# Hymba block: short convolutions, gated delta rule, output projection, final norm

A Trainium2 kernel in Tile, and a series of changes to it. Each change is traced through the code, then its result is given.

The kernel projects the input with split F32R matmuls into `pj` PSUM tiles, and `post` turns every projected piece into a generator (`a_tile`, `b_tile`, `z_tile`) that waits in the queue `convs`. For each of 24 fronts (8 heads, 3 pieces) `dn_front` builds the decay matrices and stores them in DRAM buffers, `inverse` inverts 32 by 32 blocks on GpSimd for two fronts at a time, and `dn_back` completes the inverse and carries the delta-rule state. `pump` interleaves these generators with the matmuls by an estimated clock, so the code order of their instructions is fixed while the kernel is traced. Tile orders accesses to the same tile or DRAM buffer by that code order; DVE runs in program order throughout, and SP does so during the `net` phase. The last part multiplies by `w_out`, adds the residual and normalises.

## The inputs

The reference program's inputs, by name, type and shape:

~~~text
x_prompt: float32 [1, 1024, 2048]
x_sample: float32 [1, 64, 2048]
state_conv_a: float32 [1, 1, 2, 1024]
state_conv_qkv: float32 [1, 1, 3, 3072]
state_delta: float32 [1, 1, 8, 128, 128]
meta_tokens: float32 [16, 2048]
norm_w: float32 [1, 2048]
w_in: float32 [1, 2048, 8208]
conv_a_w: float32 [1, 3, 1024]
conv_qkv_w: float32 [1, 4, 3072]
a_log: float32 [1, 8]
dt_bias: float32 [1, 8]
o_norm_w: float32 [1, 128]
w_out: float32 [1, 2048, 2048]
final_norm_w: float32 [2048]
~~~

## The kernel

This version passes the check below. Parts that the changes do not touch are left out, as marked.

~~~python
from collections import deque
from contextlib import ExitStack
import concourse.bass as bass
import concourse.tile as tile
from concourse import mybir
from concourse._compat import with_exitstack
F32 = mybir.dt.float32
F32R = mybir.dt.float32r
BF16 = mybir.dt.bfloat16
I32 = mybir.dt.int32
AF = mybir.ActivationFunctionType
ALU = mybir.AluOpType
PSUM = bass.MemoryType.PSUM
DRAM = bass.MemoryType.DRAM
P = 128
D = 2048
NK = D // P
NM = 16
NS = 64
NP_ = 1024
NH = 8
NCH = 9
NG = 3 * NH
EPS = 1e-6
BIG = 1e4
PIECES = ((0, 336), (336, 384), (720, 384))
PW = 384
KQ, QQ, VQ, ZQ = 0, 1, 2, 3
AB, AC, AX, AZ = 0, 1, 2, 3
# ... lines 30 to 33 left out
K_CW, K_CA, K_SQ, K_SA, K_NW, K_OW, K_AL, K_DT = 0, 96, 120, 192, 208, 224, 225, 233
NKP = 241
class Timed:
    def __init__(self, eng, clk, key, fixed, per):
        self._e, self._c, self._k, self._f, self._p = eng, clk, key, fixed, per
    def __getattr__(self, name):
        fn = getattr(self._e, name)
        def call(out, *a, **k):
            n = 1
            for d in out.shape[1:]:
                n *= d
            c = self._c
            c[self._k] = max(c[self._k], c["pe"]) + self._f + n * self._p
            return fn(out, *a, **k)
        return call
@with_exitstack
def hymba_kernel(ctx: ExitStack, tc: tile.TileContext, hT, x_prompt, x_sample, w_in, w_ba, w_out, cst1, cst2, par,
                 s_delta, fnw, y_p, y_s, o_ca, o_cq, o_dp, o_ds):
    nc = tc.nc
    clk = {"pe": 0.0, "dve": 0.0, "act": 0.0}
    V = Timed(nc.vector, clk, "dve", 0.09, 0.00104)
    S = Timed(nc.scalar, clk, "act", 0.2, 0.00083)
    G, T, Q = nc.gpsimd, nc.tensor, nc.sync
    def mm(out, lhsT, rhs, start, stop):
        n = 1
        for d in rhs.shape[1:]:
            n *= d
        if lhsT.dtype == F32R:
            clk["pe"] += max(n / 2400 + 0.003, 0.107)
        else:
            clk["pe"] += 4 * max(n, lhsT.shape[1]) / 2400
        T.matmul(out, lhsT, rhs, start=start, stop=stop)
    def tr(out, in_, idn):
        clk["pe"] += 0.105
        T.transpose(out, in_, idn)
    dram = ctx.enter_context(tc.tile_pool(name="dram", bufs=1, space=DRAM))
    scr = [[[dram.tile([P, PW], F32, tag=f"s{h}{w}{p}", name=f"scr{h}{w}{p}") for p in range(3)] for w in range(4)]
           for h in range(NH)]
    yscr = [[dram.tile([P, PW], F32, tag=f"y{t}{p}", name=f"yscr{t}{p}") for p in range(3)] for t in range(16)]
    gscr = dram.tile([NH * NCH, P], F32, tag="gscr", name="gscr")
    e_in, e_out = ([dram.tile([1, 61952], F32, tag=f"{n}{i}", name=f"{n}{i}") for i in range(6)]
                   for n in ("e_in", "e_out"))
    knd, atd, qsd = ([dram.tile([P, 3, P], F32, tag=f"{n}{i}", name=f"{n}{i}") for i in range(NG)]
                     for n in ("knd", "atd", "qsd"))
    btd = [dram.tile([64, 3, 64], F32, tag=f"btd{i}", name=f"btd{i}") for i in range(NG)]
    kmd = [dram.tile([P, P], F32, tag=f"kmd{i}", name=f"kmd{i}") for i in range(NH)]
    def strided(t, dims):
        return bass.AP(t.tensor, t.offset, dims)
    def whole(t):
        return strided(t, [[416, P], [4448, 3], [1, P]])
    def blocks(t):
        return strided(t, [[4448, 12], [416, 32], [1, 32]])
    cpool = ctx.enter_context(tc.tile_pool(name="cpool", bufs=1))
    big = ctx.enter_context(tc.tile_pool(name="big", bufs=4))
    wpool = ctx.enter_context(tc.tile_pool(name="wpool", bufs=2))
    pj = ctx.enter_context(tc.tile_pool(name="pj", bufs=4, space=PSUM))
    mix = ctx.enter_context(ExitStack())
    cv = mix.enter_context(tc.tile_pool(name="cv", bufs=2))
    def const(shape, name, dt=F32):
        return cpool.tile(shape, dt, tag=name, name=name)
    pk = const([P, NKP], "pk")
    Q.dma_start(pk, par)
    cst = const([P, NC1], "cst")
    ident = cst[:, C_ID:C_ID + P]
    cah = const([P, 24], "cah")
    owh = const([P, 1], "owh")
    st_q = const([P, 24, 2, 3], "st_q")
# ... lines 101 to 105 left out
    nbeg = const([P, NH, NCH], "nbeg")
    kds = const([P, NH, NCH], "kds")
    kdm = const([P, NH], "kdm")
    egl = const([P, NH, NCH], "egl")
    egs = const([P, NH], "egs")
    def rsqrt(y, t, v):
        V.tensor_scalar(t.bitcast(I32), v.bitcast(I32), 1, None, ALU.logical_shift_right)
        V.tensor_scalar(y.bitcast(I32), t.bitcast(I32), -1, 0x5F3759DF, ALU.mult, ALU.add)
        for _ in range(3):
            V.tensor_tensor(t, y, y, ALU.mult)
            V.scalar_tensor_tensor(t, t, -0.5, v, ALU.mult, ALU.mult)
            V.scalar_tensor_tensor(y, t, 1.5, y, ALU.add, ALU.mult)
    def rsqrt_of(pool, v, n, tag):
        y = pool.tile([P, n], F32, tag=tag + "y", name=tag + "y")
        t = pool.tile([P, n], F32, tag=tag + "t", name=tag + "t")
        rsqrt(y, t, v)
        return y
    big0 = big.tile([P, NK, 672], F32R, tag="big0", name="x0", bufs=1)
    xh, xl = [big0[:, :, 0:336]], [big0[:, :, 336:672]]
    raws = [big.tile([P, NK, PW], F32, tag="big", name=f"raw{p}") for p in (0, 1)]
    def x_tiles(p):
        for o, name in ((xh, "xh"), (xl, "xl")):
            o.append(big.tile([P, NK, PW], F32R, tag="big", name=f"{name}{p}"))
    x_tiles(1)
    convs = deque()
    gens = []
    done = set()
    state, scales, inv_done, pool_free = {}, {}, {}, [0.0]
    running = {}
    def step(it):
        try:
            d = next(it[1])
        except StopIteration:
            return False
        it[0] = max(clk.values()) + (d or 0.0)
        return True
    def pump():
        moved = True
        while moved:
            moved = False
            for k in list(running):
                if running[k][0] <= clk["pe"]:
                    moved = True
                    if not step(running[k]):
                        del running[k]
        while convs and clk["dve"] - clk["pe"] < 0.7:
            if not step(convs[0]):
                convs.popleft()
    def flush_convs():
        while convs:
            if not step(convs[0]):
                convs.popleft()
    class Weights:
        def __init__(self, specs, shape, *places):
            self.specs, self.shape, self.places = specs, shape, places
            self.bufs = [sum(p[2][i] for p in places) for i in range(2)]
            self.ahead = self.bufs[1]
            self.i = self.n_load = self.n_split = 0
            self.raw, self.out = deque(), deque()
        def room(self, i, kind, dt=F32R):
            pool, tag, bufs = self.places[i % len(self.places)]
            return pool.tile(self.shape, dt, tag=tag + kind, name="w" + kind, bufs=bufs[kind != "r"])
        def load(self):
            wr = self.room(self.n_load, "r", F32)
            Q.dma_start(wr, self.specs[self.n_load])
            self.raw.append(wr)
            self.n_load += 1
        def split(self):
            while self.n_load < min(self.n_split + self.bufs[0], len(self.specs)):
                self.load()
            wr = self.raw.popleft()
            wh = self.room(self.n_split, "h")
            S.copy(wh, wr)
            wl = self.room(self.n_split, "l")
            V.tensor_tensor(wl, wr, wh.bitcast(F32), ALU.subtract)
            self.out.append((wh, wl))
            self.n_split += 1
        def get(self):
            while self.n_split < min(self.i + self.ahead, len(self.specs)):
                self.split()
            self.i += 1
            return self.out.popleft()
    halo = {}
    def keep(w, src, i=0):
        t = cv.tile([P, 3], F32, tag=f"halo{w}{i}", name="halo", bufs=1)
        halo[w, i] = t[:, :src.shape[1]]
        V.tensor_copy(halo[w, i], src)
    def cvt(name, tag="raw"):
        return cv.tile([P, 387 if tag == "raw" else PW], F32, tag=tag, name=name,
                       bufs={"raw": 3, "acc": 2, "ac": 3}[tag])
    def taps(out, raw, n, w, width):
        V.tensor_scalar(out[:, :n], raw[:, 0:n], w[:, 0:1], None, ALU.mult)
        V.scalar_tensor_tensor(out[:, :n], raw[:, 1:1 + n], w[:, 1:2], out[:, :n], ALU.mult, ALU.add)
        yield
        for j in range(2, width):
            V.scalar_tensor_tensor(out[:, :n], raw[:, j:j + n], w[:, j:j + 1], out[:, :n], ALU.mult, ALU.add)
    def z_tile(h, p, ps):
        t = cvt("th")
        if p == 0:
            zr = cvt("zr")
            V.tensor_tensor(zr[:, :320], ps[:, 16:336], rs0[:, 16:336], ALU.mult)
            S.activation(t[:, :320], zr[:, :320], AF.Tanh, scale=0.5)
            yield
            o = cvt("zo", "acc")
            V.scalar_tensor_tensor(o[:, 0:64], t[:, 0:64], 1.0, zr[:, 0:64], ALU.add, ALU.mult)
            V.scalar_tensor_tensor(o[:, P:PW], t[:, 64:320], 1.0, zr[:, 64:320], ALU.add, ALU.mult)
            V.memset(o[:, 64:P], 0.0)
        else:
            o = cvt("zo", "acc")
            S.activation(t[:, :PW], ps[:, :PW], AF.Tanh, scale=0.5)
            V.scalar_tensor_tensor(o, t[:, :PW], 1.0, ps[:, :PW], ALU.add, ALU.mult)
        Q.dma_start(scr[h][ZQ][p], o)
        done.add((ZQ, h, p))
        if p:
            yield
    def b_tile(h, w, p, ps):
        t24 = {QQ: 0, KQ: 8, VQ: 16}[w] + h
        raw = cvt("raw")
        if p == 0:
            n = 339
            m0 = 12 if w == QQ else 0
            V.tensor_tensor(raw[:, 86:342], ps[:, 80:336], rs0[:, 80:336], ALU.mult)
            V.tensor_tensor(raw[:, 3:67], ps[:, 16:80], rs0[:, 16:80], ALU.mult)
            V.tensor_tensor(raw[:, 70 + m0:86], ps[:, m0:16], rs0[:, m0:16], ALU.mult)
            V.tensor_copy(raw[:, 0:3], pk[:, K_SQ + 3 * t24:K_SQ + 3 * t24 + 3])
            V.memset(raw[:, 67:70 + m0], 0.0)
            V.tensor_copy(st_q[:, t24, 0, :], raw[:, 64:67])
            keep(w, raw[:, 339:342], h % 2)
        else:
            n = PW
            S.copy(raw[:, 3:387], ps[:, :PW])
            V.tensor_copy(raw[:, 0:3], halo[w, h % 2])
            if p == 2:
                V.tensor_copy(st_q[:, t24, 1, :], raw[:, 384:387])
            else:
                keep(w, raw[:, 384:387], h % 2)
        yield
        acc = cvt("acc", "acc")
        yield from taps(acc, raw, n, pk[:, K_CW + 4 * t24:K_CW + 4 * t24 + 4], 4)
        S.activation(raw[:, :n], acc[:, :n], AF.Tanh, scale=0.5)
        yield
        if p == 0:
            o = cvt("co", "acc")
            for d, s, m in ((0, 0, 64), (64, 67, 16), (P, 83, 256)):
                V.scalar_tensor_tensor(o[:, d:d + m], raw[:, s:s + m], 1.0, acc[:, s:s + m], ALU.add, ALU.mult)
            V.memset(o[:, 80:P], 0.0)
        else:
            o = acc
            V.scalar_tensor_tensor(o, raw[:, :PW], 1.0, acc, ALU.add, ALU.mult)
        Q.dma_start(scr[h][w][p], o)
        done.add((w, h, p))
    apc = {}
    def a_tile(j, w, p, ps):
# ... lines 259 to 304 left out
        else:
            acc = apc.pop(p)
            y = cvt("ya", "raw")
            m = 320 if p == 0 else PW
# ... lines 309 to 319 left out
    def post(kind, i, w, p, ps):
        if kind == "a":
            g = a_tile(i, w, p, ps)
        elif w == ZQ:
            g = z_tile(i, p, ps)
        else:
            g = b_tile(i, w, p, ps)
        it = [0.0, g]
        if step(it):
            convs.append(it)
    TILE0 = {("a", AB): 0, ("a", AC): 8, ("a", AX): 16, ("a", AZ): 24,
             ("b", QQ): 32, ("b", KQ): 40, ("b", VQ): 48, ("b", ZQ): 56}
    SKIP = {("a", AB): 16, ("a", AC): 14, ("a", AX): 14, ("a", AZ): 16,
            ("b", QQ): 12, ("b", KQ): 0, ("b", VQ): 0, ("b", ZQ): 16}
    ALLP = (0, 1, 2)
    AORD = (AC, AX, AZ, AB)
    jobs = [("a", j, w, (p,)) for p in ALLP for j in (0, 1) for w in AORD]
    NFIRST = len(jobs) // 3
# ... lines 338 to 342 left out
    YORD = [k for k in range(NK) if k not in (7, 15)] + [15, 7]
    stream = [None]
    def project(js, first=lambda k: None):
        ps = {}
        for j in js:
            for p in j[3]:
                ps[j[:3] + (p,)] = pj.tile([P, 512], F32, tag="pj", name=f"pj{p}")
# ... lines 350 to 363 left out
    def project_all(n):
        for _ in range(n):
            for key, ps in project([jobs.pop(0)]).items():
                post(*key, ps)
    with ExitStack() as pro:
        xs = pro.enter_context(tc.tile_pool(name="xs", bufs=1))
        pp = pro.enter_context(tc.tile_pool(name="pp", bufs=1, space=PSUM))
        one = xs.tile([P, P], F32, tag="one", name="one")
        V.memset(one, 1.0)
        W = stream[0] = Weights(chunks[:12 * NFIRST], [P, 4, P], (wpool, "w", (2, 2)), (xs, "p", (2, 2)))
        def x_load(o, p, k, n):
            a, m = PIECES[p]
            Q.dma_start(o[:, :, :m], hT[:, k:k + n, a:a + m])
        def x_pair(p, i):
            n = PIECES[p][1]
            if p < 2:
                return raws[p][:, 2 * i:2 * i + 2, :n]
            t = xs.tile([P, 2, PW], F32, tag="xr", name="xr", bufs=3)
            x_load(t, p, 2 * i, 2)
            return t
        def x_square(t, acc, i, eng):
            n = t.shape[2]
            d = acc if i == 0 else xs.tile([P, 2, PW], F32, tag="sq", name="sq", bufs=2)
            if eng is S:
                S.activation(d[:, :, :n], t, AF.Square)
            else:
                eng.tensor_tensor(d[:, :, :n], t, t, ALU.mult)
            if i:
                G.tensor_tensor(acc[:, :, :n], acc[:, :, :n], d[:, :, :n], ALU.add)
        def x_rstd(p, acc, out):
            n = PIECES[p][1]
            ps = pp.tile([P, 512], F32, tag="pp", name="ssx")
# ... lines 396 to 400 left out
            v = xs.tile([P, 3], F32, tag="v", name="v")
# ... lines 402 to 406 left out
            dg = xs.tile([P, 3, P], F32, tag="dg", name="dg")
            V.tensor_tensor(dg, ident[:, None, :].to_broadcast([P, 3, P]), r[:, :, None].to_broadcast([P, 3, P]),
                            ALU.mult)
            yield X_LAG[3]
            ps = pp.tile([P, 512], F32, tag="pp", name="rsx")
# ... lines 412 to 415 left out
        def x_split(p, i, t):
            for j in range(2):
                k, n = 2 * i + j, t.shape[2]
                w = pk[:, K_NW + k:K_NW + k + 1]
                S.activation(xh[p][:, k, :n], t[:, j], AF.Copy, scale=w)
                V.scalar_tensor_tensor(xl[p][:, k, :n], t[:, j], w, xh[p][:, k, :n].bitcast(F32), ALU.mult,
                                       ALU.subtract)
        def x_later(p):
            acc = xs.tile([P, 2, PW], F32, tag="acc", name="sqa")
            ahead = deque()
            for i in range(NK):
                while len(ahead) < (3 if p == 2 else 1) and i + len(ahead) < NK:
                    ahead.append(x_pair(p, (i + len(ahead)) % 8))
                t = ahead.popleft()
# ... lines 430 to 433 left out
                if i == 8:
                    yield X_LAG[1]
                    rsb = xs.tile([P, PW], F32, tag="rsb", name="rsb")
                    yield from x_rstd(p, acc, rsb)
                    yield X_LAG[4]
                    if p == 2:
                        x_tiles(2)
                G.tensor_tensor(t, t, rsb[:, None, :].to_broadcast([P, 2, PW]), ALU.mult)
                yield X_LAG[5]
                x_split(p, i - 8, t)
        X_LAG = (0.1, 2.6, 0.0, 3.4, 0.0, 1.8)
# ... lines 445 to 451 left out
        acc = xs.tile([P, 2, PW], F32, tag="acc", name="sqa")
        split = set()
        def first(kc):
            if kc in split:
                return
            split.add(kc)
            for i in (kc // 2, kc // 2 + 1):
                if i < 3:
                    x_square(x_pair(0, i), acc, i, G)
                x_split(0, i, x_pair(0, i))
        W.ahead = 1
        held = project([jobs.pop(0), jobs.pop(0)], first)
        W.ahead = 4
        for j in range(3, 8):
            x_square(x_pair(0, j), acc, j, S)
        held.update(project([jobs.pop(0)]))
        for _ in x_rstd(0, acc, rs0):
            pass
# ... lines 470 to 472 left out
        def posts(kc):
            if kc == 4:
                for key, ps in held.items():
                    post(*key, ps)
        for key, ps in project([jobs.pop(0)], posts).items():
            post(*key, ps)
        project_all(NFIRST - 4)
        for p in (1, 2):
            while running:
                clk["pe"] += 0.5
                pump()
# ... lines 484 to 487 left out
    with ExitStack() as pro:
        xs = pro.enter_context(tc.tile_pool(name="gate", bufs=1))
        pp = pro.enter_context(tc.tile_pool(name="pg", bufs=2, space=PSUM))
        wb = xs.tile([P, NK, 16], F32, tag="wb", name="wb")
        Q.dma_start(wb, w_ba)
        project_all(1)
        wbs = xs.tile([P, NK, 32], F32R, tag="wbs", name="wbs")
        S.copy(wbs[:, :, 0:16], wb)
        V.tensor_tensor(wbs[:, :, 16:32], wb, wbs[:, :, 0:16].bitcast(F32), ALU.subtract)
        lg = xs.tile([32, NCH * P], F32, tag="lg", name="lg")
        V.memset(lg[:, 80:P], 0.0)
        for p in range(3):
            a, n = PIECES[p]
            ps = pj.tile([P, 512], F32, tag="pj", name="pjb")
# ... lines 502 to 510 left out
        def gate():
            tl = xs.tile([P, NCH, 32], F32, tag="tl", name="tl")
            for c in range(NCH):
                tp = pp.tile([P, P], F32, tag="pp", name="tp")
# ... lines 515 to 517 left out
            def t72(name):
                return xs.tile([P, NH, NCH], F32, tag=name, name=name)
# ... lines 520 to 526 left out
            V.tensor_scalar(nb, th, -0.5, -0.5, ALU.mult, ALU.add)
            V.tensor_tensor(la, la, pk[:, K_DT:K_DT + 8, None].to_broadcast([P, NH, NCH]), ALU.add)
            ab = t72("ab")
            S.activation(ab, la, AF.Abs)
# ... lines 531 to 544 left out
            ea = xs.tile([P, 8], F32, tag="ea", name="ea")
            S.activation(ea, pk[:, K_AL:K_AL + 8], AF.Exp)
            V.tensor_scalar(ea, ea, -1.0, None, ALU.mult)
            g = t72("g")
            V.tensor_tensor(g, po, ea[:, :, None].to_broadcast([P, NH, NCH]), ALU.mult)
            c2 = xs.tile([P, NC2], F32, tag="c2", name="c2")
            Q.dma_start(c2, cst2)
            yield 2.8
            def summed(col, c0, c1):
                o = pp.tile([P, NH, NCH], F32, tag="pp", name="sm")
                mm(o[:, :, c0:c1], c2[:, col:col + P], g[:, :, c0:c1], True, True)
                return o[:, :, c0:c1]
            V.tensor_copy(gc[:, :, 0:1], summed(C_TRI0, 0, 1))
            V.tensor_copy(gc[:, :, 1:], summed(C_TRI, 1, NCH))
            gl, glm = t72("gl"), xs.tile([P, NH, 1], F32, tag="glm", name="glm")
# ... lines 560 to 563 left out
            tp = pp.tile([P, P], F32, tag="pp", name="tp")
            tr(tp[:72, :], gc.rearrange("p h c -> p (h c)"), ident)
            gr = xs.tile([72, P], F32, tag="gr", name="gr")
            V.tensor_copy(gr, tp[:72, :])
            Q.dma_start(gscr, gr)
            yield 0.3
            S.activation(egl, gl, AF.Exp)
            V.tensor_copy(egs, egl[:, :, 0])
            eg = t72("eg")
            S.activation(eg, gc, AF.Exp)
            V.tensor_tensor(nbeg, eg, nb, ALU.mult)
            V.tensor_tensor(gl, gl, gc, ALU.subtract)
            V.tensor_scalar(gl, gl, 0.0, None, ALU.min)
            S.activation(kds, gl, AF.Exp)
            yield 0.3
            V.tensor_scalar(kds[:, :, 0], kds[:, :, 0], cst[:, C_RS:C_RS + 1], None, ALU.mult)
            V.tensor_tensor(glm, glm, gc[:, :, 0:1], ALU.subtract)
            V.tensor_scalar(glm, glm, 0.0, None, ALU.min)
            S.activation(kdm, glm[:, :, 0], AF.Exp)
            V.tensor_scalar(kdm, kdm, cst[:, C_RM:C_RM + 1], None, ALU.mult)
        running["gate"] = [0.0, gate()]
        project_all(1)
        while running:
            clk["pe"] += 0.5
            pump()
    done.add("gate")
    net = ExitStack()
    net.enter_context(tc.manual_schedule(engines={mybir.EngineType.SP}))
    dn = net.enter_context(tc.tile_pool(name="dn", bufs=1))
    pd = net.enter_context(tc.tile_pool(name="pd", bufs=3, space=PSUM))
    po_ = net.enter_context(tc.tile_pool(name="po", bufs=1, space=PSUM))
    def tmp(name, tag, bufs, shape=(P, 3, P)):
        return dn.tile(list(shape), F32, tag=tag, name=name, bufs=bufs)
    def psd(name):
        return pd.tile([P, 4, P], F32, tag="pd", name=name)
    b32 = dn.tile([P, 3, P], F32, tag="b32", name="b32")
    b64 = dn.tile([P, 3, P], F32, tag="b64", name="b64")
    V.memset(b32, 0.0)
    V.memset(b64, 0.0)
    for e in e_out:
        Q.dma_start(whole(e), b32)
    def part(t, r, c, n):
        return bass.AP(t.tensor, t.offset + 416 * r + c, [[416, n], [4448, 3], [1, n]])
    def dn_front(h, p):
        f = 3 * h + p
        kq = tmp("kq", "kq", 1, (P, 3, 2, P))
        for i, w in ((0, KQ), (1, QQ)):
            Q.dma_start(kq[:, :, i, :], scr[h][w][p].rearrange("p (c t) -> p c t", t=P))
        gr = tmp("gr", "gr", 1)
        r0 = h * NCH + 3 * p
        Q.dma_start(gr, gscr[None, r0:r0 + 3, :].to_broadcast([P, 3, P]))
        yield 4.0
        c3 = slice(3 * p, 3 * p + 3)
        ss = dn.tile([P, 6], F32, tag="ss", name="ss", bufs=2)
        jk = dn.tile([P, P], BF16, tag="jk", name="jk")
        pq_ = psd("psq")
        for c in range(3):
            tr(pq_[:, c, :], kq[:, c, 1, :], ident)
        for c in range(3):
            S.activation(jk, pq_[:, c, :], AF.Square, accum_out=ss[:, 3 + c:4 + c])
        yield 0.0
        pk_ = psd("psk")
        for c in range(3):
            tr(pk_[:, c, :], kq[:, c, 0, :], ident)
        for c in range(3):
            S.activation(jk, pk_[:, c, :], AF.Square, accum_out=ss[:, c:c + 1])
        kn = tmp("kn", "kn", 1)
        V.tensor_tensor(kn, pk_[:, 0:3, :], kds[:, h, c3, None].to_broadcast([P, 3, P]), ALU.mult)
        Q.dma_start(knd[f], kn)
        if p == 0:
            km = dn.tile([P, P], F32, tag="km", name="km")
            V.tensor_scalar(km, pk_[:, 0, :], kdm[:, h:h + 1], None, ALU.mult)
            Q.dma_start(kmd[h], km)
        yield 0.3
        V.tensor_scalar(ss, ss, 4 * EPS, None, ALU.add)
        rq = rsqrt_of(dn, ss, 6, "rq")
        cq = scales[f] = dn.tile([P, 12], F32, tag="cq", name="cq", bufs=6)
        V.tensor_scalar(cq[:, 0:3], rq[:, 3:6], float(P) ** -0.5, None, ALU.mult)
        V.tensor_tensor(cq[:, 3:6], hb[:, h, c3], rq[:, 0:3], ALU.mult)
        V.tensor_tensor(rq[:, 3:6], rq[:, 0:3], rq[:, 0:3], ALU.mult)
        V.tensor_tensor(cq[:, 6:9], nbeg[:, h, c3], rq[:, 3:6], ALU.mult)
        V.tensor_tensor(cq[:, 9:12], nb[:, h, c3], rq[:, 3:6], ALU.mult)
        yield 0.0
        bm = tmp("bm", "bm", 1)
        for c in range(3):
            cc = 3 * p + c
            V.scalar_tensor_tensor(bm[:, c, :], gr[:, c, :], gc[:, h, cc:cc + 1], cst[:, C_MS:C_MS + P], ALU.subtract,
                                   ALU.max)
        S.activation(bm, bm, AF.Exp, scale=-1.0)
        at = tmp("at", "at", 1)
        for c in range(3):
            cc = 3 * p + c
            V.scalar_tensor_tensor(at[:, c, :], gr[:, c, :], gc[:, h, cc:cc + 1], cst[:, C_MT:C_MT + P], ALU.subtract,
                                   ALU.min)
        S.activation(at, at, AF.Exp)
        S.activation(gr, gr, AF.Exp)
        if p == 0:
            V.memset(bm[64:P, 0, 0:64], 0.0)
            V.memset(at[0:64, 0, 64:P], 0.0)
        yield 0.0
        bt = tmp("bt", "bt", 1, (64, 3, 64))
        for c in range(3):
            pm = psd("psm")
            mm(pm[:, 0:2, :], kq[:, c, 0, :], kq[:, c, :, :], True, True)
            V.scalar_tensor_tensor(bm[:, c, :], pm[:, 0, :], cq[:, 9 + c:10 + c], bm[:, c, :], ALU.mult, ALU.mult)
            V.tensor_tensor(bt[:, c, :], pm[0:64, 0, 64:P], at[0:64, c, 64:P], ALU.mult)
            V.tensor_tensor(at[:, c, :], pm[:, 1, :], at[:, c, :], ALU.mult)
            yield 0.0
        V.tensor_tensor(kq[:, :, 1, :], kq[:, :, 1, :], gr, ALU.mult)
        yield 0.2
        Q.dma_start(whole(e_in[f % 6]), bm)
        Q.dma_start(btd[f], bt)
        Q.dma_start(atd[f], at)
        Q.dma_start(qsd[f], kq[:, :, 1, :])
    def inverse(g):
        eT = dn.tile([24, 32, 32], F32, tag="eT", name="eT")
        sl = [(2 * g + i) % 6 for i in range(2)]
        for i, e in enumerate(sl):
            G.dma_start(eT[12 * i:12 * i + 12], blocks(e_in[e]))
        G.memset(eT.rearrange("m a b -> m (a b)")[:, 0:1024:33], 1.0)
        tm = dn.tile([24, 240], F32, tag="tm", name="tm")
        for j in range(1, 31):
            n = 31 - j
            t = tm[:, 0:n * j].rearrange("m (i r) -> m i r", r=j)
            G.tensor_tensor(t, eT[:, j + 1:32, j:j + 1].to_broadcast([24, n, j]),
                            eT[:, j:j + 1, 0:j].to_broadcast([24, n, j]), ALU.mult)
            G.tensor_tensor(eT[:, j + 1:32, 0:j], eT[:, j + 1:32, 0:j], t, ALU.add)
        for i, e in enumerate(sl):
            G.dma_start(blocks(e_out[e]), eT[12 * i:12 * i + 12])
        pool_free[0] = inv_done[g] = max(clk["pe"] + EL[0], pool_free[0]) + EL[1]
    EL = (5.0, 40.0)
    def dn_fronts():
        for f in range(NG):
            h, p = divmod(f, 3)
            while f % 2 == 0 and f - backs[0] > 4:
                yield 1.0
            while not {(KQ, h, p), (QQ, h, p)} <= done:
                yield 1.0
            yield from dn_front(h, p)
            if f % 2:
                inverse(f // 2)
    def dn_backs():
        for f in range(NG):
            h, p = divmod(f, 3)
            while f // 2 not in inv_done or not {(VQ, h, p), (ZQ, h, p)} <= done:
                yield 1.0
            if inv_done[f // 2] > clk["pe"]:
                yield inv_done[f // 2] - max(clk.values())
            yield from dn_back(h, p)
            backs[0] += 1
    def dn_back(h, p):
        f = 3 * h + p
        cq = scales.pop(f)
        tn = tmp("tn", "tn", 1)
        Q.dma_start(tn, whole(e_out[f % 6]))
        for r in (32, 96):
            Q.dma_start(b32[r:r + 32, :, r - 32:r], part(e_in[f % 6], r, r - 32, 32))
        vT = tmp("vT", "tb", 2)
        Q.dma_start(vT.rearrange("p c t -> p (c t)"), scr[h][VQ][p])
        kq = tmp("kq", "kqb", 1, (P, 3, 2, P))
        Q.dma_start(kq[:, :, 0, :], scr[h][KQ][p].rearrange("p (c t) -> p c t", t=P))
        Q.dma_start(b64[0:64, :, 64:P], btd[f])
        kn = tmp("kn", "knb", 1)
        Q.dma_start(kn, knd[f])
        if p == 0:
            km = dn.tile([P, P], F32, tag="kmb", name="km")
            Q.dma_start(km, kmd[h])
            s = dn.tile([P, P], F32, tag="s", name="s0", bufs=2)
            Q.dma_start(s, s_delta[h])
            state[h] = s
        at = tmp("at", "atb", 1)
        Q.dma_start(at, atd[f])
        Q.dma_start(kq[:, :, 1, :], qsd[f])
        yield 4.0
        ti = tmp("ti", "ti", 1)
        V.transpose(ti.rearrange("p c t -> p (c t)"), tn.rearrange("p c t -> p (c t)"))
        yield 0.3
        px = psd("psx")
        for c in range(3):
            mm(px[:, c, :], b32[:, c, :], ti[:, c, :], True, True)
        x = tmp("x", "tb", 2)
        S.copy(x, px[:, 0:3, :])
        yield 0.3
        py = psd("psy")
        for c in range(3):
            mm(py[:, c, :], tn[:, c, :], x[:, c, :], True, True)
        V.tensor_tensor(ti, ti, py[:, 0:3, :], ALU.add)
        pv = psd("psv")
        for c in range(3):
            tr(pv[:, c, :], vT[:, c, :], ident)
        vb = tmp("vb", "vb", 1)
        V.tensor_tensor(vb, pv[:, 0:3, :], cq[:, 3:6, None].to_broadcast([P, 3, P]), ALU.mult)
        zg = tmp("zg", "tb", 2)
        Q.dma_start(zg.rearrange("p c t -> p (c t)"), scr[h][ZQ][p])
        yield 0.3
        po = po_.tile([P, 4, P], F32, tag="po", name="po")
        for c in range(3):
            cc = 3 * p + c
            s = state[h]
            pr = psd("psr")
            r = dn.tile([P, P], F32, tag="u", name="r", bufs=2)
# ... lines 765 to 774 left out
            u = dn.tile([P, P], F32, tag="u1", name="u1", bufs=1)
# ... lines 776 to 784 left out
            u = dn.tile([P, P], F32, tag="u", name="u", bufs=2)
            S.copy(u, pu[:, 0, :])
            yield 1.05
            pn = psd("psn")
            mm(pn[:, 0, :], kn[:, c, :], u, True, True)
            if cc == 0:
                mm(pn[:, 1, :], km, u, True, True)
            sn = dn.tile([P, P], F32, tag="s", name="sn", bufs=2)
            if cc == 0:
                so = dn.tile([P, P], F32, tag="u", name="so", bufs=2)
# ... lines 795 to 800 left out
            mm(po[:, c, :], kq[:, c, 1, :], s, False, True)
            state[h] = sn
            yield 0.2
        if p == 2:
            Q.dma_start(o_dp[h], state[h])
        ss = dn.tile([P, 3], F32, tag="so2", name="so2", bufs=2)
        jk = dn.tile([P, P], BF16, tag="jk", name="jk")
# ... lines 808 to 811 left out
        V.tensor_scalar(ss, ss, EPS, None, ALU.add)
        ro = rsqrt_of(dn, ss, 3, "ro")
        V.tensor_tensor(ro, ro, cq[:, 0:3], ALU.mult)
        on = tmp("on", "tb", 2)
        V.tensor_tensor(on, po[:, 0:3, :], ro[:, :, None].to_broadcast([P, 3, P]), ALU.mult)
        yield 3.2
        pot = psd("pot")
# ... lines 819 to 826 left out
        done.add(("y", 8 + h, p))
    backs = [0]
    running["front"] = [0.0, dn_fronts()]
    running["back"] = [0.0, dn_backs()]
# ... lines 831 to 835 left out
    def y_tiles(p):
        if p == 1:
            y0, yh = None, big.tile([P, NK, PW], F32R, tag="big", name="yh1")
        else:
            y0 = big.tile([P, NK, 672], F32R, tag="big0", name=f"yh{p}", bufs=1)
            yh, yl = y0[:, :, 0:PW], y0[:, :, 256:640]
        if p:
            yl = big.tile([P, NK, PW], F32R, tag="big", name=f"yl{p}")
        ys[p] = (yh, yl, y0)
    def y_loads(p, order, room, depth):
        m = 320 if p == 0 else PW
        ahead = deque()
        for i, k in enumerate(order):
            while len(ahead) < depth and i + len(ahead) < NK:
                j = order[i + len(ahead)]
                while ("y", j, p) not in done:
                    yield 1.0
                yr = room()
# ... lines 854 to 870 left out
    def h_tile(p):
        hres[p] = big.tile([P, 3, D], F32, tag="big", name=f"hres{p}")
    def h_load(p, t, n):
        ns = slice(n * 512, (n + 1) * 512)
        r, src, _ = rows[p][t]
        Q.dma_start(hres[p][:r, t, ns], src[:, ns])
    def products(o, p, t, k, wh, wl, first, last):
        yh, yl = ys[p][:2]
        ts = slice(t * P, (t + 1) * P)
        mm(o, yh[:, k, ts], wh, first, False)
        if p or t:
            mm(o, yl[:, k, ts], wh, False, False)
        mm(o, yh[:, k, ts], wl, False, last)
    def block(p, n, weights, order):
        pool = pj if n % 2 else pj2
        ps = [pool.tile([P, 512], F32, tag="pj", name=f"po{t}") for t in range(3)]
        for i, k in enumerate(order):
            wh, wl = weights(i)
            for t in range(3):
                products(ps[t], p, t, k, wh, wl, i == 0, i == NK - 1)
            if i in (4, 7, 10):
                h_load(p, i // 3 - 1, n)
            pump()
        return ps
    project_all(len(jobs) - 1)
    while running:
        clk["pe"] += 0.5
        pump()
    net.close()
    ob = ctx.enter_context(tc.tile_pool(name="ob", bufs=1, side="right"))
    pj2 = ctx.enter_context(tc.tile_pool(name="pj2", bufs=4, space=PSUM))
    W = Weights([w_out[n, k] for p in range(3) for n in range(4) for k in (range(NK) if p or n else YORD)
                 if p < 2 or n < 3], [P, 512], (ob, "wo", (5, 4)))
    yroom = lambda: ob.tile([P, PW], F32, tag="yr", name="yr", bufs=3)
# ... lines 905 to 911 left out
    def late(i):
        return W.get()
    def first_weights(i):
        while ready[0] < min(i + 2, NK):
            step(y0)
        return W.get()
# ... lines 918 to 922 left out
    of = ctx.enter_context(tc.tile_pool(name="of", bufs=1))
    fw = of.tile([P, D], F32, tag="fw", name="fw")
    def evac(p, t, n, ps, ssq):
        ns = slice(n * 512, (n + 1) * 512)
        r, hr = rows[p][t][0], hres[p]
        if r == NS:
            sl = of.tile([NS, 512], F32, tag="sl", name="sl")
            S.copy(sl, ps[NS:P, :])
            V.tensor_tensor(hr[:NS, t, ns], ps[:NS, :], hr[:NS, t, ns], ALU.add)
            V.tensor_tensor(hr[:NS, t, ns], hr[:NS, t, ns], sl, ALU.add)
        else:
            V.tensor_tensor(hr[:, t, ns], ps, hr[:, t, ns], ALU.add)
        jk = of.tile([P, 512], BF16, tag="jk", name="jk")
        S.activation(jk[:r], hr[:r, t, ns], AF.Square, accum_out=ssq[:r, t, n:n + 1])
    def finish(p, t, ssq, spread=0):
        r, _, dst = rows[p][t]
        hr = hres[p]
        sv = of.tile([P, 1], F32, tag="sv", name="sv", bufs=2)
        if r < P:
            V.memset(sv, 1.0)
        V.tensor_reduce(sv[:r], ssq[:r, t, :], mybir.AxisListType.X, ALU.add)
        V.tensor_scalar(sv, sv, 1.0 / D, EPS, ALU.mult, ALU.add)
        ri = rsqrt_of(of, sv, 1, "rf")
# ... lines 946 to 956 left out
    FIN = 0.6
    last = []
    def after(p, ssq):
# ... lines 960 to 964 left out
        else:
            y0 = ys[2][2]
            wa = big.tile([P, 12, 512], F32R, tag="big", name="wa")
            wb = big.tile([P, 12, 512], F32R, tag="big", name="wb")
            for k in range(NK):
                wr = ob.tile([P, 512], F32, tag="wq", name="wq", bufs=2)
# ... lines 971 to 981 left out
    for p in range(3):
        ssq = of.tile([P, 3, 4], F32, tag="ssq", name="ssq", bufs=2)
        if p == 0:
            y_tiles(1)
            h_tile(1)
            running["y1"] = [0.0, y_loads(1, range(NK), yroom, 3)]
            Q.dma_start(fw, fnw[None, :].to_broadcast([P, D]))
        elif p == 2:
            h_tile(2)
        for n in range(4):
            if p == 2 and n == 3:
                while running:
                    clk["pe"] += 0.5
                    pump()
                for t in range(3):
                    h_load(p, t, n)
                for t in range(3):
                    ps = pj.tile([P, 512], F32, tag="pj", name=f"po{t}")
# ... lines 1000 to 1012 left out
        if p < 2:
            while running:
                clk["pe"] += 0.5
                pump()
# ... lines 1017 to 1037 left out
def kernel(**inputs):
# ... lines 1039 to 1042 left out
    def cols(v, n):
        v = v.reshape(-1, n, P)
        return np.ascontiguousarray(v.transpose(2, 1, 0)).reshape(P, -1)
# ... lines 1046 to 1062 left out
    for name, v in ins.items():
        v = np.ascontiguousarray(v)
        arrays[f"in_{name}"] = v
        args.append(nc.dram_tensor(f"in_{name}", v.shape, mybir.dt.from_np(v.dtype), kind="ExternalInput").ap())
    for name, shape in outs:
        args.append(nc.dram_tensor(f"out_{name}", shape, F32, kind="ExternalOutput").ap())
    with tile.TileContext(nc) as tc:
        with tc.manual_schedule(engines={mybir.EngineType.DVE}):
            hymba_kernel(tc, *args)
    r = run_bass_kernel_spmd(nc, [arrays], core_ids=[0]).results[0]
# ... lines 1073 to 1079 left out
~~~

## The check

Each version is built for the chip and then run in the instruction-level simulator with its race detector on. The run must end, and the outputs must be finite and agree with the reference within bounds. A version can fail by a data race (a PSUM bank conflict among them), a semaphore race, a deadlock, NaN or inf, wrong values, a read of memory that it has not written, or a refusal by the build. The simulator fills memory that was never written with NaN and refuses most reads of bytes that still belong to an earlier tile. Tile gives a tile its slot at its first write; tiles of one tag take their slots in the order in which the code first writes them, while other ready work may be reordered; a deadlock over slots is found when the kernel is built.

## Change 1, to the kernel above

This one passes the check and is taken as given; a later change starts from it.

~~~diff
--- before.py
+++ after.py
@@ -588,7 +588,6 @@
             pump()
     done.add("gate")
     net = ExitStack()
-    net.enter_context(tc.manual_schedule(engines={mybir.EngineType.SP}))
     dn = net.enter_context(tc.tile_pool(name="dn", bufs=1))
     pd = net.enter_context(tc.tile_pool(name="pd", bufs=3, space=PSUM))
     po_ = net.enter_context(tc.tile_pool(name="po", bufs=1, space=PSUM))
@@ -671,13 +670,13 @@
             yield 0.0
         V.tensor_tensor(kq[:, :, 1, :], kq[:, :, 1, :], gr, ALU.mult)
         yield 0.2
-        Q.dma_start(whole(e_in[f % 6]), bm)
+        Q.dma_start(whole(e_in[f % 4]), bm)
         Q.dma_start(btd[f], bt)
         Q.dma_start(atd[f], at)
         Q.dma_start(qsd[f], kq[:, :, 1, :])
     def inverse(g):
         eT = dn.tile([24, 32, 32], F32, tag="eT", name="eT")
-        sl = [(2 * g + i) % 6 for i in range(2)]
+        sl = [(2 * g + i) % 4 for i in range(2)]
         for i, e in enumerate(sl):
             G.dma_start(eT[12 * i:12 * i + 12], blocks(e_in[e]))
         G.memset(eT.rearrange("m a b -> m (a b)")[:, 0:1024:33], 1.0)
@@ -715,9 +714,9 @@
         f = 3 * h + p
         cq = scales.pop(f)
         tn = tmp("tn", "tn", 1)
-        Q.dma_start(tn, whole(e_out[f % 6]))
+        Q.dma_start(tn, whole(e_out[f % 4]))
         for r in (32, 96):
-            Q.dma_start(b32[r:r + 32, :, r - 32:r], part(e_in[f % 6], r, r - 32, 32))
+            Q.dma_start(b32[r:r + 32, :, r - 32:r], part(e_in[f % 4], r, r - 32, 32))
         vT = tmp("vT", "tb", 2)
         Q.dma_start(vT.rearrange("p c t -> p (c t)"), scr[h][VQ][p])
         kq = tmp("kq", "kqb", 1, (P, 3, 2, P))
@@ -734,7 +733,7 @@
         at = tmp("at", "atb", 1)
         Q.dma_start(at, atd[f])
         Q.dma_start(kq[:, :, 1, :], qsd[f])
-        yield 4.0
+        yield 2.5
         ti = tmp("ti", "ti", 1)
         V.transpose(ti.rearrange("p c t -> p (c t)"), tn.rearrange("p c t -> p (c t)"))
         yield 0.3
~~~

## Change 2, to the kernel above

~~~diff
--- before.py
+++ after.py
@@ -214,10 +214,9 @@
             o = cvt("zo", "acc")
             S.activation(t[:, :PW], ps[:, :PW], AF.Tanh, scale=0.5)
             V.scalar_tensor_tensor(o, t[:, :PW], 1.0, ps[:, :PW], ALU.add, ALU.mult)
+            yield
         Q.dma_start(scr[h][ZQ][p], o)
         done.add((ZQ, h, p))
-        if p:
-            yield
     def b_tile(h, w, p, ps):
         t24 = {QQ: 0, KQ: 8, VQ: 16}[w] + h
         raw = cvt("raw")
@@ -588,7 +587,6 @@
             pump()
     done.add("gate")
     net = ExitStack()
-    net.enter_context(tc.manual_schedule(engines={mybir.EngineType.SP}))
     dn = net.enter_context(tc.tile_pool(name="dn", bufs=1))
     pd = net.enter_context(tc.tile_pool(name="pd", bufs=3, space=PSUM))
     po_ = net.enter_context(tc.tile_pool(name="po", bufs=1, space=PSUM))
@@ -612,7 +610,7 @@
         gr = tmp("gr", "gr", 1)
         r0 = h * NCH + 3 * p
         Q.dma_start(gr, gscr[None, r0:r0 + 3, :].to_broadcast([P, 3, P]))
-        yield 4.0
+        yield 2.1
         c3 = slice(3 * p, 3 * p + 3)
         ss = dn.tile([P, 6], F32, tag="ss", name="ss", bufs=2)
         jk = dn.tile([P, P], BF16, tag="jk", name="jk")
@@ -643,6 +641,13 @@
         V.tensor_tensor(rq[:, 3:6], rq[:, 0:3], rq[:, 0:3], ALU.mult)
         V.tensor_tensor(cq[:, 6:9], nbeg[:, h, c3], rq[:, 3:6], ALU.mult)
         V.tensor_tensor(cq[:, 9:12], nb[:, h, c3], rq[:, 3:6], ALU.mult)
+        kn = tmp("kn", "kn", 1)
+        V.tensor_tensor(kn, pk_[:, 0:3, :], kds[:, h, c3, None].to_broadcast([P, 3, P]), ALU.mult)
+        Q.dma_start(knd[f], kn)
+        if p == 0:
+            km = dn.tile([P, P], F32, tag="km", name="km")
+            V.tensor_scalar(km, pk_[:, 0, :], kdm[:, h:h + 1], None, ALU.mult)
+            Q.dma_start(kmd[h], km)
         yield 0.0
         bm = tmp("bm", "bm", 1)
         for c in range(3):
@@ -734,7 +739,7 @@
         at = tmp("at", "atb", 1)
         Q.dma_start(at, atd[f])
         Q.dma_start(kq[:, :, 1, :], qsd[f])
-        yield 4.0
+        yield 2.5
         ti = tmp("ti", "ti", 1)
         V.transpose(ti.rearrange("p c t -> p (c t)"), tn.rearrange("p c t -> p (c t)"))
         yield 0.3
~~~

The change delays z_tile's store past a yield, drops manual scheduling of SP, shortens two waits, and adds a second kn and km computation after cq. Two things are to be checked: whether pk_ can keep its pd slot until its later reads without deadlock against dn_back's tiles, and whether the acc slot held across z_tile's yield is always released.

`pd` has three slots, each one 2 KiB bank; with four for `pj` and one for `po` that fills the eight banks which the Trainium skill's PSUM page gives. `pk_` now stays open across one suspension, `yield 0.3`, until the second `kn` and `km`. `pq_` and each `pm` are read before the next yield. In `dn_back`, `px` is emptied by `S.copy(x, px[:, 0:3, :])` before `py` is allocated, `py` by a `V.tensor_tensor` before `pv`, and `pu` by `S.copy(u, pu[:, 0, :])` before `pn`. Beside `pk_` these find a slot, and each wait names a read that stands earlier in the code. The second `kn` waits only for the first one's store and writes the same values to `knd[f]`.

For p = 1 or 2 `z_tile` yields with `o` in one of two `acc` slots, and its store is traced later, even behind piece 0's own `zo` and its store. SP is free to reorder in this phase, and the store needs only `o`, which DVE has already written in program order. It can run before other SP stores whose data is not ready, so the slot is released and the next `acc` tile gets it.

Verdict: it passes the check.

Result: the version passed the check.

## Change 3, on top of change 1

~~~diff
--- before.py
+++ after.py
@@ -71,7 +71,7 @@
            for h in range(NH)]
     yscr = [[dram.tile([P, PW], F32, tag=f"y{t}{p}", name=f"yscr{t}{p}") for p in range(3)] for t in range(16)]
     gscr = dram.tile([NH * NCH, P], F32, tag="gscr", name="gscr")
-    e_in, e_out = ([dram.tile([1, 61952], F32, tag=f"{n}{i}", name=f"{n}{i}") for i in range(6)]
+    e_in, e_out = ([dram.tile([1, 61952], F32, tag=f"{n}{i}", name=f"{n}{i}") for i in range(4)]
                    for n in ("e_in", "e_out"))
     knd, atd, qsd = ([dram.tile([P, 3, P], F32, tag=f"{n}{i}", name=f"{n}{i}") for i in range(NG)]
                      for n in ("knd", "atd", "qsd"))
@@ -130,7 +130,7 @@
     convs = deque()
     gens = []
     done = set()
-    state, scales, inv_done, pool_free = {}, {}, {}, [0.0]
+    state, scales, t32, inv_done, pool_free = {}, {}, {}, {}, [0.0]
     running = {}
     def step(it):
         try:
@@ -214,10 +214,9 @@
             o = cvt("zo", "acc")
             S.activation(t[:, :PW], ps[:, :PW], AF.Tanh, scale=0.5)
             V.scalar_tensor_tensor(o, t[:, :PW], 1.0, ps[:, :PW], ALU.add, ALU.mult)
+            yield
         Q.dma_start(scr[h][ZQ][p], o)
         done.add((ZQ, h, p))
-        if p:
-            yield
     def b_tile(h, w, p, ps):
         t24 = {QQ: 0, KQ: 8, VQ: 16}[w] + h
         raw = cvt("raw")
@@ -588,6 +587,7 @@
             pump()
     done.add("gate")
     net = ExitStack()
+    net.enter_context(tc.manual_schedule(engines={mybir.EngineType.SP}))
     dn = net.enter_context(tc.tile_pool(name="dn", bufs=1))
     pd = net.enter_context(tc.tile_pool(name="pd", bufs=3, space=PSUM))
     po_ = net.enter_context(tc.tile_pool(name="po", bufs=1, space=PSUM))
@@ -611,7 +611,7 @@
         gr = tmp("gr", "gr", 1)
         r0 = h * NCH + 3 * p
         Q.dma_start(gr, gscr[None, r0:r0 + 3, :].to_broadcast([P, 3, P]))
-        yield 4.0
+        yield 2.1
         c3 = slice(3 * p, 3 * p + 3)
         ss = dn.tile([P, 6], F32, tag="ss", name="ss", bufs=2)
         jk = dn.tile([P, P], BF16, tag="jk", name="jk")
@@ -626,14 +626,6 @@
             tr(pk_[:, c, :], kq[:, c, 0, :], ident)
         for c in range(3):
             S.activation(jk, pk_[:, c, :], AF.Square, accum_out=ss[:, c:c + 1])
-        kn = tmp("kn", "kn", 1)
-        V.tensor_tensor(kn, pk_[:, 0:3, :], kds[:, h, c3, None].to_broadcast([P, 3, P]), ALU.mult)
-        Q.dma_start(knd[f], kn)
-        if p == 0:
-            km = dn.tile([P, P], F32, tag="km", name="km")
-            V.tensor_scalar(km, pk_[:, 0, :], kdm[:, h:h + 1], None, ALU.mult)
-            Q.dma_start(kmd[h], km)
-        yield 0.3
         V.tensor_scalar(ss, ss, 4 * EPS, None, ALU.add)
         rq = rsqrt_of(dn, ss, 6, "rq")
         cq = scales[f] = dn.tile([P, 12], F32, tag="cq", name="cq", bufs=6)
@@ -642,6 +634,13 @@
         V.tensor_tensor(rq[:, 3:6], rq[:, 0:3], rq[:, 0:3], ALU.mult)
         V.tensor_tensor(cq[:, 6:9], nbeg[:, h, c3], rq[:, 3:6], ALU.mult)
         V.tensor_tensor(cq[:, 9:12], nb[:, h, c3], rq[:, 3:6], ALU.mult)
+        kn = tmp("kn", "kn", 1)
+        V.tensor_tensor(kn, pk_[:, 0:3, :], kds[:, h, c3, None].to_broadcast([P, 3, P]), ALU.mult)
+        Q.dma_start(knd[f], kn)
+        if p == 0:
+            km = dn.tile([P, P], F32, tag="km", name="km")
+            V.tensor_scalar(km, pk_[:, 0, :], kdm[:, h:h + 1], None, ALU.mult)
+            Q.dma_start(kmd[h], km)
         yield 0.0
         bm = tmp("bm", "bm", 1)
         for c in range(3):
@@ -689,12 +688,15 @@
             G.tensor_tensor(eT[:, j + 1:32, 0:j], eT[:, j + 1:32, 0:j], t, ALU.add)
         for i, e in enumerate(sl):
             G.dma_start(blocks(e_out[e]), eT[12 * i:12 * i + 12])
+        for i, e in enumerate(sl):
+            t32[2 * g + i] = tn = tmp("tn", "tn", 2)
+            G.dma_start(tn, whole(e_out[e]))
         pool_free[0] = inv_done[g] = max(clk["pe"] + EL[0], pool_free[0]) + EL[1]
     EL = (5.0, 40.0)
     def dn_fronts():
         for f in range(NG):
             h, p = divmod(f, 3)
-            while f % 2 == 0 and f - backs[0] > 4:
+            while f % 2 == 0 and f - backs[0] >= 4:
                 yield 1.0
             while not {(KQ, h, p), (QQ, h, p)} <= done:
                 yield 1.0
@@ -713,8 +715,7 @@
     def dn_back(h, p):
         f = 3 * h + p
         cq = scales.pop(f)
-        tn = tmp("tn", "tn", 1)
-        Q.dma_start(tn, whole(e_out[f % 4]))
+        tn = t32.pop(f)
         for r in (32, 96):
             Q.dma_start(b32[r:r + 32, :, r - 32:r], part(e_in[f % 4], r, r - 32, 32))
         vT = tmp("vT", "tb", 2)
~~~

The change cuts e_in and e_out to four buffers, loads tn in inverse, tightens the dn_fronts guard, moves kn and km, restores manual SP scheduling, and delays z_tile's store. Two things are to be checked: whether dn_back reads e_in[f % 4] before the front four later overwrites it, odd f included, and whether two tn slots suffice without deadlock.

The test `f - backs[0] >= 4` lets an even f start once backs up to f - 4 have finished, so `e_in[f % 4]` has been read. An odd f is not tested; the even test before it guarantees backs only up to f - 5, so the guard leaves `e_in[f % 4]` of back f - 4 open. That fault could only show in a run. For `tn`, `inverse` loads two tiles into two slots; the next pair waits for `dn_back`'s reads, and GpSimd is not under `manual_schedule`, so no circle starts there.

`z_tile` now yields between writing `o` and `Q.dma_start(scr[h][ZQ][p], o)`. `project_all` posts all pieces of one job in a row, one step each. Take a ZQ job with pieces 0, 1 and 2. Piece 0 stops before allocating `o`; pieces 1 and 2 write theirs and hold both `acc` slots.

`convs` resumes piece 0 first. Its `zo` needs a third `acc` slot. The slots are freed by the stores of pieces 1 and 2, which stand behind piece 0's store on program-ordered SP, and that store needs piece 0's `zo`. The circle closes while the kernel is built, before any run.

Verdict: it deadlocks.

Result: the version deadlocked.

~~~text
DeadlockException: Deadlock detected!
Tile hres0_19862 (needed by I-19986, InstDMACopy from kernel.py::876) is waiting for a slot of tag 'big' of pool 'big' (bufs=4); all of that tag's slots are held by xh1_350, xh2_1516, xl1_351, xl2_1517.
Tile zo_3965 (needed by I-3966, InstTensorScalarPtr from kernel.py::47) is waiting for a slot of tag 'acc' of pool 'cv' (bufs=2); all of that tag's slots are held by zo_3925, zo_3929.
If the tiles on a line above must be live at the same time, raise bufs= for their tag or give some of them another tag.
  line 1069, in kernel: with tile.TileContext(nc) as tc:
~~~

## Change 4, on top of change 2

~~~diff
--- before.py
+++ after.py
@@ -587,6 +587,7 @@
             pump()
     done.add("gate")
     net = ExitStack()
+    net.enter_context(tc.manual_schedule(engines={mybir.EngineType.SP}))
     dn = net.enter_context(tc.tile_pool(name="dn", bufs=1))
     pd = net.enter_context(tc.tile_pool(name="pd", bufs=3, space=PSUM))
     po_ = net.enter_context(tc.tile_pool(name="po", bufs=1, space=PSUM))
@@ -610,7 +611,7 @@
         gr = tmp("gr", "gr", 1)
         r0 = h * NCH + 3 * p
         Q.dma_start(gr, gscr[None, r0:r0 + 3, :].to_broadcast([P, 3, P]))
-        yield 2.1
+        yield 4.0
         c3 = slice(3 * p, 3 * p + 3)
         ss = dn.tile([P, 6], F32, tag="ss", name="ss", bufs=2)
         jk = dn.tile([P, P], BF16, tag="jk", name="jk")
@@ -739,7 +740,7 @@
         at = tmp("at", "atb", 1)
         Q.dma_start(at, atd[f])
         Q.dma_start(kq[:, :, 1, :], qsd[f])
-        yield 2.5
+        yield 4.0
         ti = tmp("ti", "ti", 1)
         V.transpose(ti.rearrange("p c t -> p (c t)"), tn.rearrange("p c t -> p (c t)"))
         yield 0.3
~~~

The change restores manual scheduling of SP and the two 4.0 waits, keeping the second kn and km computation and z_tile's delayed store. Two things are to be checked: whether SP's program order can serve z_tile's store and both knd stores without a cycle over acc and kn slots, and whether pk_ can hold its pd slot until its last read without deadlock.

`z_tile` writes `o` for p = 1 or 2, yields, and only then reaches `Q.dma_start(scr[h][ZQ][p], o)`; for p = 0 it yields before it allocates `o`. `project_all` posts every piece of a job before it takes the next, one step each. After a ZQ job with pieces 0, 1 and 2, pieces 1 and 2 hold both slots of `acc`, and piece 0 holds none.

`pump` steps only `convs[0]`, so piece 0 resumes first: its `V.scalar_tensor_tensor(o[:, 0:64], ...)` needs a third `acc` slot. A slot is freed by the store of piece 1 or 2. In the code both stores follow piece 0's store, and `manual_schedule` keeps SP in that order. Piece 0's store needs piece 0's `o`, which waits for the slot. DVE, also in program order, stops there, and the projections behind it never release the x tiles of tag `big`.

The two `knd` stores add no circle, since the first precedes the second `kn` in the code. `pk_` occupies a `pd` slot until its DVE reads and has no part in the circle over `acc`.

Verdict: it deadlocks.

Result: the version deadlocked.

~~~text
DeadlockException: Deadlock detected!
Tile hres0_19964 (needed by I-20088, InstDMACopy from kernel.py::882) is waiting for a slot of tag 'big' of pool 'big' (bufs=4); all of that tag's slots are held by xh1_354, xh2_1520, xl1_355, xl2_1521.
Tile zo_3960 (needed by I-3961, InstTensorScalarPtr from kernel.py::47) is waiting for a slot of tag 'acc' of pool 'cv' (bufs=2); all of that tag's slots are held by zo_3894, zo_3898.
If the tiles on a line above must be live at the same time, raise bufs= for their tag or give some of them another tag.
  line 1075, in kernel: with tile.TileContext(nc) as tc:
~~~
